# A change to a kernel

A Trainium2 kernel in Tile for eight cores. Each change is traced through the code before it is run; then its result is given, and at the end why.

## The inputs

From the reference program:

~~~python
D_MODEL = 2048
BATCH = 1
SEQ = 256
DEPTH = 2
PLE_DIM = 256
EPS = 1e-6
QBLK = 128
NEG_INF = -1e30
BIG = 1e6
NSA_HEADS = 8
NSA_KV = 2
NSA_GROUP = NSA_HEADS // NSA_KV
NSA_HD = 128
CMP_STRIDE = 16
CMP_LEN = 2 * CMP_STRIDE
SEL_LEN = 64
SEL_TOPK = 16
WIN = 512
N_BRANCH = 3
DIFF_HEADS = 8
DIFF_QK = 64
DIFF_V = 2 * DIFF_QK
A_Q = NSA_HEADS * NSA_HD
A_KV = NSA_KV * NSA_HD
A_GATE = NSA_HEADS * N_BRANCH
B_QK = DIFF_HEADS * 2 * DIFF_QK
B_V = DIFF_HEADS * DIFF_V
ATTN_IN = A_Q + 6 * A_KV + A_GATE + 2 * B_QK + B_V
MIX_OUT = A_Q + B_V
LRU_W = D_MODEL
LRU_BLOCKS = 8
LRU_BW = LRU_W // LRU_BLOCKS
CONV_W = 4
LRU_C = 8.0
D_FF = -(-8 * D_MODEL // (3 * 256)) * 256
N_ATTN = (DEPTH + 1) // 2
N_REC = DEPTH // 2
kernel_name = "hybrid_nsa_diff_rglru_trunk"
~~~

The reference program's inputs, by name, type and shape, before any split over the cores:

~~~text
x: bfloat16 [1, 256, 2048]
p: bfloat16 [2, 1, 256, 256]
g_mix: bfloat16 [2, 2048]
g_ffn: bfloat16 [2, 2048]
g_ple: bfloat16 [2, 2048]
g_final: bfloat16 [2048]
w_in_attn: bfloat16 [1, 2048, 5656]
cmp_pe_k: bfloat16 [1, 32, 128]
cmp_w1_k: bfloat16 [1, 32, 128, 128]
cmp_w2_k: bfloat16 [1, 128, 128]
cmp_pe_v: bfloat16 [1, 32, 128]
cmp_w1_v: bfloat16 [1, 32, 128, 128]
cmp_w2_v: bfloat16 [1, 128, 128]
diff_lq1: bfloat16 [1, 64]
diff_lk1: bfloat16 [1, 64]
diff_lq2: bfloat16 [1, 64]
diff_lk2: bfloat16 [1, 64]
diff_subln: bfloat16 [1, 8, 128]
w_out_attn: bfloat16 [1, 2048, 2048]
w_in_rec: bfloat16 [1, 2048, 4096]
conv_w: bfloat16 [1, 4, 2048]
conv_b: bfloat16 [1, 2048]
lru_wa: bfloat16 [1, 8, 256, 256]
lru_ba: bfloat16 [1, 2048]
lru_wx: bfloat16 [1, 8, 256, 256]
lru_bx: bfloat16 [1, 2048]
lru_lambda: bfloat16 [1, 2048]
w_out_rec: bfloat16 [1, 2048, 2048]
w_ffn_gate: bfloat16 [2, 2048, 5632]
w_ffn_up: bfloat16 [2, 2048, 5632]
w_ffn_down: bfloat16 [2, 5632, 2048]
w_ple_proj: bfloat16 [2, 256, 2048]
w_ple_gate: bfloat16 [2, 2048, 2048]
~~~

## The kernel

This version passes the check below. Parts that the changes do not touch are left out, as marked.

~~~python
import contextlib
import concourse.bass as bass
from concourse import mybir
A8 = ("core_a", "core_b", "hbm")
BF = mybir.dt.bfloat16
HF = mybir.dt.float16
F32 = mybir.dt.float32
I32 = mybir.dt.int32
ACT = mybir.ActivationFunctionType
ALU = mybir.AluOpType
AX = mybir.AxisListType
RG = [list(range(8))]
EPS = 1e-6
NEG = -1e30
def input_shard_spec():
    return {
        "p": (None, None, None, None),
        "g_ffn": (None, A8),
        "g_ple": (None, A8),
        "g_final": (A8,),
        "cmp_pe_k": (None, A8, None),
        "cmp_w1_k": (None, A8, None, None),
# ... lines 23 to 40 left out
def kernel(tc, ins, outs):
    nc = tc.nc
    V, S, PE, GP, SY = nc.vector, nc.scalar, nc.tensor, nc.gpsimd, nc.sync
    es = contextlib.ExitStack()
    with es:
        cst = es.enter_context(tc.sbuf_pool(name="cst", bufs=1))
        wk = es.enter_context(tc.sbuf_pool(name="wk", bufs=2))
        wk1 = es.enter_context(tc.sbuf_pool(name="wk1", bufs=1))
# ... lines 49 to 51 left out
        def acc():
            return pacc.tile([128, 4, 128], F32, name="acc")
        smp = psm.tile([128, 2, 128], F32, name="small")
        def small():
            return smp[:, 0, :]
        def trp(n, dt=BF):
            return ptr.tile([128, 8, 128], dt, name="trp" if dt == BF else "trh", tag="trp")
# ... lines 59 to 61 left out
        identf = cst.tile([128, 128], F32, name="identf")
# ... lines 63 to 65 left out
        ident = cst.tile([128, 128], BF, name="ident")
        V.tensor_copy(ident[:], identf[:])
        identh = cst.tile([128, 128], HF, name="identh")
        V.tensor_copy(identh[:], identf[:])
        onesf = cst.tile([128, 128], F32, name="onesf")
        V.memset(onesf[:], 1.0)
        onec = cst.tile([128, 1], BF, name="onec")
        V.memset(onec[:], 1.0 / 2048.0)
        cmask = cst.tile([128, 128], BF, name="cmask")
# ... lines 75 to 77 left out
        kneg = cst.tile([128, 2, 15], BF, name="kneg")
        kval = cst.tile([128, 2, 15], F32, name="kval")
# ... lines 80 to 85 left out
        SYNC = mybir.DependencyInfo(mybir.DependencyClass.Sync, mybir.DependencyReason.DATA)
        def ld(out, in_, ahead=2, after=None):
            d = SY.dma_start(out=out, in_=in_)
            if len(issued) >= ahead:
                tc.add_manual_dep(d.ins, issued[-ahead], SYNC, reason="pace")
            if after is not None:
                tc.add_manual_dep(d.ins, after.ins.name, SYNC, reason="pace")
            issued.append(d.ins.name)
        def kview(ap):
            return ap.rearrange("(k p) f -> p k f", p=128)
        xN = cst.tile([128, 2, 2048], BF, name="xN", tag="xN")
        xv = ins["x"][0].rearrange("(h p) d -> p h d", p=128)
        win = kview(ins["w_in_attn"][0])
        gm = cst.tile([16, 128], BF, name="gm")
        S.dma_start(out=gm[:], in_=ins["g_mix"][0].rearrange("(j p) -> j p", p=128))
        wkvg = cst.tile([128, 16, 256], BF, name="wkvg", tag="wkvg")
        st = cst.tile([64, 128], BF, name="st")
        GP.memset(st[:], 0.0)
        lq = cst.tile([128, 4, 64], BF, name="lq")
        xs = cst.tile([128, 2, 256], BF, name="xs")
        wqq = cst.tile([128, 4, 16, 128], BF, name="wqq", tag="wqq")
        w1 = cst.tile([128, 2, 4, 128], BF, name="w1")
        w2 = cst.tile([128, 2, 128], BF, name="w2")
        wo = [cst.tile([128, 16, 256], BF, name="wo0", tag="wo"), None]
        CW = (256, 448)
        wgu = [cst.tile([128, 16, 2, CW[c]], BF, name=f"wgu{c}") for c in range(2)]
        wd = [cst.tile([128, 6, 512], BF, name=f"wd{b}") for b in range(4)]
        wgt = cst.tile([128, 16, 2, 64], BF, name="wgt")
        wpg = [None, None]
        wpp = [cst.tile([128, 2, 256], BF, name="wpp0"), None]
        wax = cst.tile([128, 2, 2, 256], BF, name="wax")
        pN = cst.tile([128, 2, 2, 256], BF, name="pN")
# ... lines 118 to 121 left out
        def stage_rows(r0, n, src, eng):
            eng.dma_start(out=st[r0:r0 + n, :], in_=src)
        OFF = (2584, 3608, 4632, 0)
        def load_q(i, b, after=None, ahead=2):
            ld(wqq[:, i, 8 * b:8 * b + 8], win[:, 8 * b:8 * b + 8, bass.ds(pid_s * 128 + OFF[i], 128)], ahead, after)
# ... lines 127 to 146 left out
        def load_gu(i, c):
            n = 8 - 4 * c
            return [(wgu[c][:, n * b:n * b + n, g, :], kview(ins[nm][i])[:, n * b:n * b + n, 256 * c:256 * c + CW[c]])
                    for b in range(2 + 2 * c) for g, nm in enumerate(("w_ffn_gate", "w_ffn_up"))]
        def load_dn(i):
            dn = ins["w_ffn_down"][i]
            out = [(wd[b][:, 0:5, :], dn[0:640, 512 * b:512 * b + 512].rearrange("(k p) f -> p k f", p=128)) for b in range(4)]
            return out + [(wd[b][64:128, 5, :], dn[640:704, 512 * b:512 * b + 512]) for b in range(4)]
        def load_ple(i):
            wpg[i] = cst.tile([128, 16, 256], BF, name=f"wpg{i}", tag="wpg")
            return [
                (wpg[i][:, 8 * b:8 * b + 8], kview(ins["w_ple_gate"][i])[:, 8 * b:8 * b + 8]) for b in range(2)]
        def load_wo(i):
            if i:
                wo[1] = cst.tile([128, 16, 256], BF, name="wo1", tag="wo")
                wpp[1] = cst.tile([128, 2, 256], BF, name="wpp1", tag="sel1")
                pend.append((wpp[1][:], kview(ins["w_ple_proj"][1])))
            src = kview(ins["w_out_rec" if i else "w_out_attn"][0])
            return [(wo[i][:, 8 * b:8 * b + 8], src[:, 8 * b:8 * b + 8]) for b in ((0, 1) if i else (1, 0))]
        class Ev:
            def __init__(self):
                self.t = None
            def set(self):
                self.t = D.t
        class Driver:
            def __init__(self, start):
                self.free = {e: start for e in ("PE", "V", "A", "Q", "D")}
                self.res = {"acc": 5, "trp": 2, "small": 1}
                self.threads, self.n, self.t, self.now = [], 0, start, 0.0
                self.loaded = 75.0
            def spawn(self, gen, pri, t=None):
                self.n += 1
                th = {"r": self.t if t is None else t, "p": pri, "n": self.n, "g": gen, "q": None, "l": 0.2}
                self.threads.append(th)
                self.fetch(th)
            def fetch(self, th):
                self.t = th["r"]
                try:
                    th["q"] = next(th["g"])
                except StopIteration:
                    self.threads.remove(th)
            def start_of(self, th):
                q = th["q"]
                if isinstance(q, tuple):
                    return max(th["r"] + (th["l"] if q[0] != "PE" else 0.0), self.free.get(q[0], 0.0))
                if isinstance(q, str):
                    return max(th["r"], self.now) if self.res[q] else None
                if isinstance(q, float):
                    return max(th["r"], q)
                q = q if isinstance(q, list) else [q]
                if any(e.t is None for e in q):
                    return None
                return max([th["r"]] + [e.t for e in q])
            def step(self):
                best = None
                for th in self.threads:
                    t = self.start_of(th)
                    if t is not None and (best is None or (t, th["p"], th["n"]) < best[0]):
                        best = ((t, th["p"], th["n"]), th)
                if best is None:
# ... lines 207 to 211 left out
                if isinstance(q, tuple):
                    if q[0] == "PE" and t - self.free["PE"] > 0.4:
                        for _ in range(int((t - self.free["PE"]) * WARM / 0.09)):
                            PE.matmul(smp[:, 1, :], ident[:], ident[:], start=True, stop=True)
# ... lines 216 to 221 left out
            def run(self):
                while self.threads:
                    self.step()
        WARM = 0.5
        D = Driver(13.0)
        def free(res):
            D.res[res] += 1
        def v(n):
            return ("V", (64 + n) / 960)
        def a(n):
            return ("A", 0.19 + n / 1200)
        def mms(ops, step=8, cost=0.064):
            for i in range(0, len(ops), step):
                part = ops[i:i + step]
                yield ("PE", cost * len(part))
                for o, l, r, st_, sp in part:
                    PE.matmul(o, l, r, start=st_, stop=sp)
# ... lines 239 to 254 left out
        def newton(x, h, key):
            y = wk1.tile([128, 1], F32, name=f"nw_y{key}{h}")
            q = wk1.tile([128, 1], F32, name=f"nw_q{key}{h}")
            yield v(1)
            V.tensor_scalar(out=y[:].bitcast(I32), in0=x.bitcast(I32), scalar1=-0.5, scalar2=1597463007.0, op0=ALU.mult, op1=ALU.add)
            for c in (-3.0, -12.0):
                yield v(64)
                V.scalar_tensor_tensor(out=q[:], in0=y[:], scalar=y[:, 0:1], in1=x, op0=ALU.mult, op1=ALU.mult)
                yield v(1)
                V.scalar_tensor_tensor(out=y[:], in0=q[:], scalar=c, in1=y[:], op0=ALU.add, op1=ALU.mult)
            return y
        def newton_now(x):
            y = None
            g = newton(x, 0, "x")
            try:
                while True:
                    next(g)
            except StopIteration as e:
                y = e.value
            return y
        gmp = trp(1)
        PE.transpose(gmp[:, 0, 0:16], gm[:], ident[0:16, 0:16])
        gmc = cst.tile([128, 16], F32, name="gmc")
        V.tensor_copy(gmc[:], gmp[:, 0, 0:16])
        jk = cst.tile([128, 2, 2048], HF, name="jk", tag="wpg")
        ssx = cst.tile([128, 2], F32, name="ssx")
        X1 = [cst.tile([128, 16, 128], HF, name=f"X1{h}", tag=f"X1{h}") for h in range(2)]
        for h in range(2):
            S.activation(jk[:, h, :], xN[:, h, :], ACT.Square, accum_out=ssx[:, h:h + 1])
        def x_norm(h):
            vx = wk.tile([128, 1], F32, name="vx")
            V.tensor_scalar(out=vx[:], in0=ssx[:, h:h + 1], scalar1=1.0 / 2048, scalar2=EPS, op0=ALU.mult, op1=ALU.add)
            y = newton_now(vx[:])
            for b in range(2):
                c = slice(1024 * b, 1024 * b + 1024)
                V.tensor_scalar(out=jk[:, h, c], in0=xN[:, h, c], scalar1=y[:, 0:1], scalar2=0.0625, op0=ALU.mult, op1=ALU.mult)
        def x_trans(h):
            tps = [trp(8, HF) for b in range(2)]
            for b in range(2):
                for k in range(8):
                    kk = b * 8 + k
                    PE.transpose(tps[b][:, k, :], jk[:, h, kk * 128:(kk + 1) * 128], identh[:])
            V.tensor_tensor(out=X1[h][:, 0:8, :], in0=tps[0][:],
                            in1=gmc[:, 0:8].unsqueeze(2).broadcast_to([128, 8, 128]), op=ALU.mult)
            for k in range(3, 8):
                S.activation(X1[h][:, 8 + k, :], tps[1][:, k, :], ACT.Copy, scale=gmc[:, 8 + k:9 + k])
            V.tensor_tensor(out=X1[h][:, 8:11, :], in0=tps[1][:, 0:3, :],
                            in1=gmc[:, 8:11].unsqueeze(2).broadcast_to([128, 3, 128]), op=ALU.mult)
# ... lines 303 to 306 left out
        H = [cst.tile([128, 2, 128], F32, name=f"H{h}") for h in range(2)]
        G = [[cst.tile([128, 8, 256], BF, name=f"G{h}{i}") for i in range(2)] for h in range(2)]
        KV = [cst.tile([128, 8, 195], HF, name=f"KV{h}") for h in range(2)]
        ZR = cst.tile([128, 8, 60], F32, name="ZR")
        SS = [[cst.tile([128, 8, 1], F32, name=f"SS{h}{i}") for i in range(6)] for h in range(2)]
        gi = [1, 1]
        def nextbuf(h):
            gi[h] ^= 1
            return G[h][gi[h]]
# ... lines 316 to 319 left out
        dq = [cst.tile([128, 128], HF, name=f"dq{h}") for h in range(2)]
        qa = [cst.tile([128, 128], HF, name=f"qa{h}") for h in range(2)]
        dk = cst.tile([128, 2, 128], HF, name="dk")
        dv = cst.tile([128, 2, 128], HF, name="dv")
        OS = [cst.tile([128, 2, 128], BF, name=f"OS{h}") for h in range(2)]
        rawT = cst.tile([128, 4, 272], HF, name="rawT")
        sel = [cst.tile([128, 4, 128], HF, name=f"sel{h}") for h in range(2)]
        KT = cst.tile([128, 2, 2, 128], HF, name="KT")
        gg = [cst.tile([128, 3], F32, name=f"gg{h}") for h in range(2)]
        vc = cst.tile([128, 128], HF, name="vc")
        Pc = cst.tile([128, 2, 128], HF, name="Pc")
        HID = [cst.tile([128, 6, 128], BF, name=f"HID{h}") for h in range(2)]
        xsel = cst.tile([128, 2, 2, 15, 4], HF, name="xsel")
        zs = cst.tile([128, 60], F32, name="zs")
        kcT = cst.tile([128, 15], HF, name="kcT")
        col = cst.tile([128, 64], F32, name="col")
        subl = cst.tile([128, 1], F32, name="subl")
        lm = cst.tile([128, 8], F32, name="lm")
# ... lines 338 to 342 left out
        E = {}
        R = {}
        def ev(*key):
            if key not in E:
                E[key] = Ev()
            return E[key]
        kcp = []
        def st_kv():
            for h in range(2):
# ... lines 352 to 356 left out
                kvs = wk1.tile([128, 195], HF, name=f"kvs{h}")
# ... lines 358 to 360 left out
                E[("kv", h)] = yield from gather(KV[h][:], kvs[:], 195)
                ev("kvsent", h).set()
        def st_small():
            yield 15.0
# ... lines 365 to 370 left out
            free("trp")
            ev("col").set()
            V.tensor_scalar(out=subl[:], in0=col[:, 44:45], scalar1=0.05, scalar2=None, op0=ALU.mult)
            for i in range(2):
                yield ("V", 0.3)
                lj = wk1.tile([128, 64], F32, name="lj")
# ... lines 377 to 382 left out
            V.tensor_scalar(out=lm[:, 5:6], in0=lm[:, 4:5], scalar1=-0.2, scalar2=None, op0=ALU.add)
            ev("lam").set()
        QT = {0: 13.9, 1: 18.6, 3: 22.0, 2: 25.4}
        def st_proj():
            for i in (0, 1, 3, 2):
# ... lines 388 to 390 left out
                for h in range(2):
                    if i == 0 and h == 1:
                        yield 14.3
                    ops = []
# ... lines 395 to 397 left out
                    yield from mms(ops, 8, 0.068)
                    D.spawn(st_projout(i, h, ps), 1)
        def st_projout(i, h, ps):
            yield 0.0
# ... lines 402 to 413 left out
            if h == 1:
                free("acc")
                if i == 2:
                    load_rec()
            ev("q", i, h).set()
        def st_prep(h):
            yield ev("kvsent", h)
# ... lines 421 to 429 left out
            free("trp")
            ev("raw", h).set()
            yield v(128)
            V.tensor_copy(sel[h][:], kvf[:, 512:1536].rearrange("p (u x) -> p u x", u=4)[:, :, bass.ds(grp_v * 128, 128)])
            yield v(3)
            gt = wk1.tile([128, 3], F32, name=f"gt{h}")
# ... lines 436 to 445 left out
            free("trp")
            ev("KT", h).set()
            yield v(3)
            V.tensor_scalar(out=gg[h][:], in0=gt[:], scalar1=0.5, scalar2=0.5, op0=ALU.mult, op1=ALU.add)
            ev("gg", h).set()
        def st_cmp():
            yield [ev("raw", 0), ev("raw", 1), ev("col")]
# ... lines 453 to 467 left out
            z = cst.tile([128, 2, 15], F32, name="z")
            zt = cst.tile([128, 2, 15], F32, name="zt")
# ... lines 470 to 481 left out
            gz = cst.tile([128, 2, 15], HF, name="gz")
# ... lines 483 to 490 left out
            V.tensor_scalar(out=kcT[:], in0=ps[:, 0, 0:15], scalar1=0.5, scalar2=None, op0=ALU.mult)
            ev("kcT").set()
            yield v(128)
            V.tensor_scalar(out=vc[0:15, :], in0=ps[0:15, 1, :], scalar1=0.5, scalar2=None, op0=ALU.mult)
            free("acc")
            ev("vc").set()
        def scores(h, c, lhs, rhs, P, mx, sm, done):
            yield "acc"
            ps = acc()
# ... lines 500 to 509 left out
            free("acc")
            done.set()
        def st_diff(h):
            nk = 128 * (h + 1)
            mx = wk1.tile([128, 2], F32, name=f"mxd{h}")
            sm = wk1.tile([128, 2], F32, name=f"smd{h}")
            P = wk1.tile([128, 2, 128 * (h + 1)], HF, name=f"Pd{h}", tag=f"gs{h}")
            yield [ev("q", 0, h)] + [ev("q", 1, kt) for kt in range(h + 1)]
            done = [Ev(), Ev()]
            for c in range(2):
                D.spawn(scores(h, c, lambda c: dq[h][64 * c:64 * c + 64, :], lambda c, kt: dk[64 * c:64 * c + 64, kt, :],
                               P, mx, sm, done[c]), 1 + h)
            yield done + [ev("lam")]
            rc = wk1.tile([128, 2], F32, name=f"rcd{h}")
            yield v(2)
# ... lines 525 to 537 left out
            PT = wk1.tile([128, 2, 128], HF, name=f"PTd{h}", tag=f"dg{h}")
# ... lines 539 to 545 left out
            oj = wk1.tile([128, 128], F32, name=f"oj{h}", tag=f"ts{h}")
            so = wk1.tile([128, 1], F32, name=f"so{h}")
# ... lines 548 to 552 left out
            ob = wk1.tile([128, 128], BF, name=f"ob{h}")
# ... lines 554 to 563 left out
            E[("od", h)] = yield from gather(G[h][1][:, :, 128:256], OS[h][:, 1, :], 128)
            ev("odsent", h).set()
        def st_nsa(h):
            nk = 128 * (h + 1)
            mx = wk1.tile([128, 3], F32, name=f"mxn{h}")
            sm = wk1.tile([128, 3], F32, name=f"smn{h}")
            P = wk1.tile([128, 2, 128 * (h + 1)], HF, name=f"Pn{h}", tag=f"th{h}")
            yield [ev("q", 3, h)] + [ev("KT", kt) for kt in range(h + 1)]
            done = [Ev(), Ev()]
            for c in range(2):
                D.spawn(scores(h, c, lambda c: qa[h][:], lambda c, kt: KT[:, c, kt, :], P, mx, sm, done[c]), 2 + h)
            yield done + [ev("gg", h)]
            rc = wk1.tile([128, 3], F32, name=f"rcn{h}")
            yield v(2)
# ... lines 578 to 591 left out
            PT = wk1.tile([128, 5, 128], HF, name=f"PTn{h}")
# ... lines 593 to 603 left out
            sc = wk1.tile([128, 15], F32, name=f"sc{h}")
# ... lines 605 to 607 left out
            yield a(15)
            S.activation(sc[:], sc[:], ACT.Exp, accum_out=sm[:, 2:3])
            yield v(1)
            V.reciprocal(rc[:, 2:3], sm[:, 2:3])
            yield v(1)
            V.tensor_tensor(out=rc[:, 2:3], in0=rc[:, 2:3], in1=gg[h][:, 0:1], op=ALU.mult)
            yield v(70)
            V.scalar_tensor_tensor(out=Pc[:, h, 0:15], in0=sc[:], scalar=rc[:, 2:3], in1=kval[:, h, :], op0=ALU.mult, op1=ALU.mult)
            yield "trp"
            yield ("PE", 0.12)
            tp = trp(1, HF)
            PE.transpose(tp[:, 0, :], Pc[:, h, :], identh[:])
            yield v(64)
            V.tensor_copy(PT[:, n, :], tp[:, 0, :])
            free("trp")
            yield ev("vc")
            yield "acc"
            yield ("PE", 0.11 * (n + 1))
            ps = acc()
            m = 0
            for c in range(2):
                for kt in range(h + 1):
                    PE.matmul(ps[:, 0, :], sel[kt][:, 2 * c + 1, :], PT[:, m, :], start=(m == 0), stop=False)
                    m += 1
            PE.matmul(ps[:, 0, :], vc[:], PT[:, n, :], start=False, stop=True)
            yield a(128)
            S.copy(OS[h][:, 0, :], ps[:, 0, :])
            free("acc")
            E[("on", h)] = yield from gather(G[h][1][:, :, 0:128], OS[h][:, 0, :], 128)
            ev("onsent", h).set()
        D.free["PE"] = 11.5
        D.spawn(st_kv(), 0, 11.0)
        while len(kcp) < 2:
            D.step()
        load_q(1, 1, after=kcp[0], ahead=99)
        load_q(3, 0, after=kcp[1], ahead=99)
        load_q(3, 1, ahead=99)
        load_q(2, 0, ahead=99)
        load_q(2, 1, ahead=99)
        SY.dma_start(out=xs[:], in_=xv[:, :, bass.ds(pid_s * 256, 256)])
        for o, i_ in load_wo(0) + load_gu(0, 0) + load_gu(0, 1):
            ld(o, i_)
        SY.dma_start(out=pN[:], in_=ins["p"][:, 0].rearrange("i (h p) d -> p i h d", p=128))
        SY.dma_start(out=wpp[0][:], in_=kview(ins["w_ple_proj"][0]))
        for n_, (o, i_) in enumerate(load_dn(0)):
            if n_ < 4:
                ld(o, i_)
            else:
                SY.dma_start(out=o, in_=i_)
        for o, i_ in load_ple(0):
            ld(o, i_)
        def load_rec():
            wir_ = cst.tile([128, 16, 2, 256], BF, name="wir", tag="wqq")
            R["wir"] = wir_
            wrv = kview(ins["w_in_rec"][0])
            for g in range(2):
                for b in range(2):
                    ld(wir_[:, 8 * b:8 * b + 8, g, :], wrv[:, 8 * b:8 * b + 8, bass.ds(pid_s * 256 + 2048 * g, 256)])
            SY.dma_start(out=wax[:, 0], in_=kview(ins["lru_wa"][0, 0]))
            SY.dma_start(out=wax[:, 1], in_=kview(ins["lru_wx"][0, 0]))
        D.spawn(st_proj(), 3)
        D.spawn(st_small(), 2)
        for h in range(2):
            D.spawn(st_prep(h), 0)
            D.spawn(st_diff(h), 1 + h)
            D.spawn(st_nsa(h), 2 + h)
        D.spawn(st_cmp(), 1)
        pend = []
        def pump(n, after):
            for _ in range(min(n, len(pend))):
                o, i_ = pend.pop(0)
                D.loaded = max(D.loaded, D.t) + 1.0
                ld(o, i_, 3 if o.shape[0] == 128 else 99, after)
        pT = {}
        PP = [[cst.tile([128, 2, 128], BF, name=f"PP{i}{h}") for h in range(2)] for i in range(2)]
        lt = cst.tile([128, 12], F32, name="lt")
        hb = cst.tile([128, 4], F32, name="hb")
        ssi = [0, 0]
        PUMP = [0, 0, 13, 0, 10, 14, 12, 99, 0, 0]
        counts = {}
        def halved(part):
            return [(o[:, q], i_[:, q]) for o, i_ in part
                    for q in ((slice(0, o.shape[1] // 2), slice(o.shape[1] // 2, o.shape[1])) if len(o.shape) > 2 and o.shape[1] > 2 else (slice(None),))]
        def once_both(key, fn):
            counts[key] = counts.get(key, 0) + 1
            if counts[key] == 2:
                fn()
        def run_now(gen):
            for _ in gen:
                pass
        def publish(h, gcol, pub, pri, final=False, pre=None):
            buf = nextbuf(h)
            pub["buf"] = buf
            hg = wk1.tile([128, 2, 128], BF, name=f"hg{h}")
            for j in range(2):
                yield from pre(j)
                if j == 1:
                    D.spawn(norm(h, pub, final), pri)
                yield v(128)
                V.tensor_scalar(out=hg[:, j, :], in0=H[h][:, j, :], scalar1=col[:, gcol + j:gcol + j + 1], scalar2=None, op0=ALU.mult)
                if final:
                    if j == 0:
                        hn = wk1.tile([128, 2, 128], BF, name=f"hn{h}", tag=f"us{h}")
                    yield "trp"
                    yield ("PE", 0.11)
                    tp = trp(1)
                    PE.transpose(tp[:, 0, :], hg[:, j, :], ident[:])
                    yield v(128)
                    V.tensor_copy(hn[:, j, :], tp[:, 0, :])
                    free("trp")
                    if j == 1:
                        yield pub["sse"]
                    e = yield from gather(buf[:, :, j * 128:(j + 1) * 128], hn[:, j, :], 128)
                else:
                    e = yield from gather(buf[:, :, j * 128:(j + 1) * 128], hg[:, j, :], 128)
                pub[j].t = e.t
        def add_acc(h, j, ps, last):
            yield v(128)
            V.tensor_tensor(out=H[h][:, j, :], in0=H[h][:, j, :], in1=ps, op=ALU.add)
            if last:
                free("acc")
        def norm(h, pub, final):
            sq = wk1.tile([128, 2, 128], BF, name=f"sq{h}")
            yield a(256)
            S.activation(sq[:], H[h][:], ACT.Square)
            yield "small"
            yield ("PE", 0.06)
            ps = small()
            for j in range(2):
                PE.matmul(ps[:, 0:1], sq[:, j, :], onec[:], start=(j == 0), stop=(j == 1))
            ssend = wk1.tile([128, 1], F32, name=f"ssend{h}")
            yield v(1)
            fed = V.tensor_scalar(out=ssend[:], in0=ps[:, 0:1], scalar1=EPS / 8, scalar2=None, op0=ALU.add)
            free("small")
            sb = SS[h][ssi[h]]
            ssi[h] += 1
            e = yield from gather(sb[:], ssend[:], 2)
            pub["sse"].set()
            if not final:
                pump(PUMP.pop(0), fed)
            yield e
            vx = wk1.tile([128, 1], F32, name=f"vx{h}")
            yield v(8)
            V.reduce_sum(vx[:], sb[:].rearrange("p r o -> p (r o)"), axis=AX.X)
            y = yield from newton(vx[:], h, "n")
            if final:
                pub["y"] = y
            else:
                dg = wk1.tile([128, 128], F32, name=f"dg{h}")
                yield v(128)
                V.tensor_scalar(out=dg[:], in0=identf[:], scalar1=y[:, 0:1], scalar2=0.0625, op0=ALU.mult, op1=ALU.mult)
                yield "small"
                yield ("PE", 0.25)
                ps = small()
                PE.matmul(ps, onesf[:], dg[:], start=True, stop=True)
                rb = wk1.tile([128, 128], F32, name=f"rb{h}")
                yield v(128)
                V.tensor_copy(rb[:], ps)
                free("small")
                pub["rb"] = rb
            pub["rbe"].set()
        def newpub():
            return {0: Ev(), 1: Ev(), "rbe": Ev(), "sse": Ev()}
        def out_proj0(h, pub, pri):
            yield ev("odsent", h)
            yield E[("od", h)]
            yield "acc"
            ps = acc()
            for jj in (1, 0):
                yield ev("odsent" if jj else "onsent", h)
                yield E[("od" if jj else "on", h)]
                for j in range(2):
                    yield from mms([(ps[:, j, :], wo[0][:, jj * 8 + r, j * 128:(j + 1) * 128],
                                     G[h][1][:, r, jj * 128:(jj + 1) * 128], r == 0 and jj == 1 and j == 0, r == 7 and jj == 0 and j == 1)
                                    for r in range(8)])
            once_both("wo", lambda: pend.extend(halved(load_wo(1))))
            yield from publish(h, 18, pub, pri, pre=lambda j: add_acc(h, j, ps[:, j, :], j == 1))
        def dense(pub, ps, ws):
            buf = pub["buf"]
            for j in range(2):
                yield pub[j]
                for q, w in enumerate(ws):
                    yield from mms([(ps[:, q, :], w(2 * r + j), buf[:, r, j * 128:(j + 1) * 128], j == 0 and r == 0 and q == 0,
                                     j == 1 and r == 7 and q == len(ws) - 1) for r in range(8)])
        def gu(t, g):
            if t is None:
                return lambda k: wgt[:, k].rearrange("p g f -> p (g f)")
            if t < 2:
                return lambda k: wgu[0][:, k, g, t * 128:t * 128 + 128]
            return lambda k: wgu[1][:, k, g, t * 128 - 256:t * 128 - 128]
        def act_pair(h, t0, ps, pub, done):
            yield pub["rbe"]
            rb = pub["rb"]
            rbb = rb[:].unsqueeze(1).broadcast_to([128, 2, 128])
            gs = wk1.tile([128, 2, 128], F32, name=f"gs{h}")
            th = wk1.tile([128, 2, 128], F32, name=f"th{h}")
            us = wk1.tile([128, 2, 128], BF, name=f"us{h}")
            sl = wk1.tile([128, 2, 128], BF, name=f"sl{h}")
            yield v(256)
            V.tensor_tensor(out=gs[:], in0=ps[:, 0:2, :], in1=rbb, op=ALU.mult)
            yield v(256)
            V.scalar_tensor_tensor(out=us[:], in0=ps[:, 2:4, :], scalar=0.5, in1=rbb, op0=ALU.mult, op1=ALU.mult)
            free("acc")
            yield a(256)
            S.activation(th[:], gs[:], ACT.Tanh, scale=0.5)
            yield v(256)
            V.scalar_tensor_tensor(out=sl[:], in0=th[:], scalar=1.0, in1=gs[:], op0=ALU.add, op1=ALU.mult)
            yield v(128)
            V.tensor_tensor(out=HID[h][:, t0:t0 + 2, :], in0=us[:], in1=sl[:], op=ALU.mult)
            done.set()
        def act_4a(h, pa, pub, done):
            yield pub["rbe"]
            rb = pub["rb"]
            gs = wk1.tile([128, 128], F32, name=f"gs4{h}")
            th = wk1.tile([128, 128], F32, name=f"th4{h}")
            sl = wk1.tile([128, 128], BF, name=f"sl4{h}")
            ts = wk1.tile([128, 128], F32, name=f"ts{h}")
            tl = wk1.tile([128, 128], F32, name=f"tl{h}")
            yield v(128)
            V.tensor_tensor(out=ts[:], in0=pa[:, 1, :], in1=rb[:], op=ALU.mult)
            yield v(128)
            V.tensor_tensor(out=gs[:], in0=pa[:, 0, :], in1=rb[:], op=ALU.mult)
            free("acc")
            yield a(128)
            S.activation(tl[0:64, :], ts[0:64, :], ACT.Tanh, scale=0.5)
            yield a(128)
            S.activation(th[:], gs[:], ACT.Tanh, scale=0.5)
            yield v(128)
            V.scalar_tensor_tensor(out=ts[0:64, :], in0=tl[0:64, :], scalar=1.0, in1=ts[0:64, :], op0=ALU.add, op1=ALU.mult)
            yield v(128)
            V.scalar_tensor_tensor(out=sl[:], in0=th[:], scalar=1.0, in1=gs[:], op0=ALU.add, op1=ALU.mult)
            yield a(128)
            S.activation(tl[64:128, :], ts[0:64, :], ACT.Copy, scale=0.5)
            yield v(128)
            V.tensor_tensor(out=HID[h][64:128, 5, :], in0=ts[64:128, :], in1=tl[64:128, :], op=ALU.mult)
            pub["sl4"] = sl
            done.set()
        def act_4b(h, pb, pub, dep, done):
            yield [dep, pub["rbe"]]
            us = wk1.tile([128, 128], BF, name=f"us4{h}")
            yield v(128)
            V.scalar_tensor_tensor(out=us[:], in0=pb[:, 0, :], scalar=0.5, in1=pub["rb"][:], op0=ALU.mult, op1=ALU.mult)
            free("acc")
            yield v(96)
            V.tensor_tensor(out=HID[h][:, 4, :], in0=us[:], in1=pub["sl4"][:], op=ALU.mult)
            done.set()
        evs = []
        def evac(dst, src, b, done):
            if b in (1, 2):
                yield a(512)
                evs.append(S.copy(dst, src))
            else:
                yield v(512)
                evs.append(V.tensor_copy(dst, src))
            free("acc")
            done.set()
        def ffn(h, i, pub, pri, nxt):
            yield pub[0]
            done = [Ev() for _ in range(4)]
            for g0 in range(2):
                if i == 0:
                    yield [43.0, 53.6][g0]
                yield "acc"
                ps = acc()
                yield from dense(pub, ps, [gu(2 * g0 + t, g) for t, g in ((0, 0), (1, 0), (0, 1), (1, 1))])
                D.spawn(act_pair(h, 2 * g0, ps, pub, done[g0]), pri - 1)
                if i == 0 and g0 == 0:
                    once_both("gu0", lambda: pend.extend(halved(load_gu(1, 0))))
            assert i == 0 or len(pend) <= 16
            if h == 0:
                yield v(1100)
                V.tensor_copy(wgt[:], wgu[1][:, :, :, 384:448])
            yield "acc"
            pa = acc()
            yield from dense(pub, pa, [gu(4, 0), gu(None, None)])
            D.spawn(act_4a(h, pa, pub, done[2]), pri - 1)
            yield "acc"
            pb = acc()
            yield from dense(pub, pb, [gu(4, 1)])
            D.spawn(act_4b(h, pb, pub, done[2], done[3]), pri - 1)
            if i == 0:
                once_both("gu1", lambda: pend.extend(halved(load_gu(1, 1))))
            yield done[:2]
            assert i == 0 or len(pend) <= 4
            snd = cst.tile([128, 2, 8, 128], BF, name="snd", tag=f"X1{h}")
            ab = nextbuf(h)
            got = []
            for j in range(2):
                sent = [Ev(), Ev()]
                for b in range(2):
                    yield "acc"
                    ps = acc()
                    if i == 0 and j == 0:
                        yield 63.0
                    for ks in ((0, 1, 2, 3), (5, 4)):
                        ops = []
                        for m in range(4):
                            c0 = (2 * (4 * b + m) + j) * 128
                            ops += [(ps[:, m, :], wd[c0 // 512][:, k, c0 % 512:c0 % 512 + 128], HID[h][:, k, :],
                                     k == 0 and m == 0, k == 4 and m == 3) for k in ks]
                        if ks[0]:
                            yield done
                        yield from mms(ops)
                    D.spawn(evac(snd[:, j, 4 * b:4 * b + 4, :].rearrange("p s f -> p (s f)"),
                                 ps[:].rearrange("p a b -> p (a b)"), 2 * j + b, sent[b]), 0)
                if j == 0:
                    D.spawn(sender(h, ab, snd, j, sent, got), 0)
                else:
                    if i == 0:
                        once_both("dn", lambda: pend.extend(halved(load_dn(1))))
                    yield sent
                    e = yield from gather(ab[:, :, 128:256], snd[:, 1], 128, True)
                    got.append(e)
            def summed(j):
                yield got[j]
                yield "acc"
                ps = acc()
                yield from mms([(ps[:, 0, :], ident[:], ab[:, r, j * 128:(j + 1) * 128], r == 0, r == 7) for r in range(8)])
                yield from add_acc(h, j, ps[:, 0, :], True)
            pub = newpub()
            yield from publish(h, 22 + 2 * i, pub, h, pre=summed)
            yield pub[0]
            yield "acc"
            ps = acc()
            ww = wpg[i]
            yield from dense(pub, ps, [(lambda j: lambda k: ww[:, k, j * 128:(j + 1) * 128])(j) for j in range(2)])
            if i == 0:
                once_both("ple", load_ple1)
            yield pub["rbe"]
            zz = wk1.tile([128, 2, 128], F32, name=f"zz{h}", tag=f"gs{h}")
            yield v(256)
            V.tensor_tensor(out=zz[:], in0=ps[:, 0:2, :], in1=pub["rb"][:].unsqueeze(1).broadcast_to([128, 2, 128]), op=ALU.mult)
            free("acc")
            yield a(256)
            S.activation(zz[:], zz[:], ACT.Tanh, scale=0.5)
            yield ev("PP", i, h)
            yield v(256)
            V.scalar_tensor_tensor(out=zz[:], in0=zz[:], scalar=1.0, in1=PP[i][h][:], op0=ALU.add, op1=ALU.mult)
            def gated(j):
                yield v(128)
                V.tensor_tensor(out=H[h][:, j, :], in0=H[h][:, j, :], in1=zz[:, j, :], op=ALU.add)
            nxt.append(gated)
        def sender(h, ab, snd, j, sent, got):
            yield sent
            e = yield from gather(ab[:, :, 0:128], snd[:, 0], 128, True)
            got.append(e)
        def load_ple1():
            pend.extend(halved(load_ple(1)))
        def ple_proj(i):
            if i == 0:
                yield 57.0
            else:
                yield [ev("PP", 0, 1), ev("xb", 0)]
            if i == 0:
                for l in range(2):
                    yield "trp"
                    yield ("PE", 0.4)
                    tp = trp(4)
                    for h in range(2):
                        for d in range(2):
                            PE.transpose(tp[:, d * 2 + h, :], pN[:, l, h, d * 128:(d + 1) * 128], ident[:])
                    pT[l] = cst.tile([128, 2, 2, 128], BF, name=f"pT{l}")
                    yield v(512)
                    V.tensor_copy(pT[l][:].rearrange("p d h t -> p (d h) t"), tp[:, 0:4, :])
                    free("trp")
                dcv = cst.tile([128, 8, 128], HF, name="dcv", tag="pN")
                R["dcv"] = dcv
                for q in range(8):
                    yield ("Q", 0.35)
                    GP.tensor_scalar(out=dcv[:, q, :], in0=identh[:], scalar1=col[:, 28 + q:29 + q], scalar2=None, op0=ALU.mult)
            for h in range(2):
                yield "acc"
                ps = acc()
                yield from mms([(ps[:, j, :], wpp[i][:, d, j * 128:(j + 1) * 128], pT[i][:, d, h, :], d == 0, d == 1)
                                for j in range(2) for d in range(2)])
                yield a(256)
                S.activation(PP[i][h][:], ps[:, 0:2, :], ACT.Copy, scale=0.5)
                free("acc")
                ev("PP", i, h).set()
        def rec_consts():
            yield [ev("col"), ev("kcT")]
            yield 48.0
            yield ("V", 0.1)
            R["xb"] = cst.tile([128, 2, 260], HF, name="xb", tag="rawT")
            R["hs"] = cst.tile([128, 2, 256], F32, name="hs", tag="w1")
            V.memset(R["xb"][:, :, 0:3], 0.0)
            yield a(2)
            S.activation(lt[:, 0:2], col[:, 42:44], ACT.Abs)
            yield a(2)
            S.activation(lt[:, 2:4], lt[:, 0:2], ACT.Exp, scale=-1.0)
            yield v(2)
            V.tensor_scalar(out=lt[:, 2:4], in0=lt[:, 2:4], scalar1=1.0, scalar2=None, op0=ALU.add)
            yield ("A", 2.8)
            S.activation(lt[:, 4:6], lt[:, 2:4], ACT.Ln)
            S.activation(lt[:, 0:2], lt[:, 2:4], ACT.Exp)
            yield v(2)
            V.tensor_scalar(out=lt[:, 6:8], in0=col[:, 42:44], scalar1=-1.0, scalar2=0.0, op0=ALU.mult, op1=ALU.max)
            yield v(2)
            V.tensor_tensor(out=lt[:, 4:6], in0=lt[:, 4:6], in1=lt[:, 6:8], op=ALU.add)
            yield v(2)
            V.tensor_scalar(out=lt[:, 8:10], in0=lt[:, 4:6], scalar1=-4.0, scalar2=None, op0=ALU.mult)
            yield v(2)
            V.tensor_scalar(out=lt[:, 10:12], in0=lt[:, 4:6], scalar1=4.0, scalar2=None, op0=ALU.mult)
            yield v(2)
            V.tensor_scalar(out=hb[:], in0=col[:, 38:42], scalar1=0.5, scalar2=None, op0=ALU.mult)
        def rec(h, pub):
            wir = R["wir"]
            xb, hs = R["xb"], R["hs"]
            t0 = 128 * h
            blk = lambda g, j: (lambda k: wir[:, k, g, j * 128:(j + 1) * 128])
            yield pub[0]
            yield "acc"
            px = acc()
            yield from dense(pub, px, [blk(0, j) for j in range(2)])
            gdone = Ev()
            D.spawn(gelu(h, pub, blk, gdone), h)
            yield pub["rbe"]
            rbb = pub["rb"][:].unsqueeze(1).broadcast_to([128, 2, 128])
            yield v(256)
            V.tensor_tensor(out=xb[:, :, 3 + t0:131 + t0], in0=px[:, 0:2, :], in1=rbb, op=ALU.mult)
            free("acc")
            ev("xb", h).set()
            tmp = cst.tile([128, 5, 2, 128], F32, name="tmp", tag="xN" if h == 0 else "wkvg")
            xc, aa, a2 = (tmp[:, i] for i in range(3))
            th = tmp[:, 3:5].rearrange("p a b c -> p (a b) c")
            xcb = wk1.tile([128, 2, 128], BF, name=f"xcb{h}")
            if h == 1:
                yield ev("xb", 0)
            yield "acc"
            pc = acc()
            dcv = R["dcv"]
            for j in range(2):
                yield from mms([(pc[:, j, :], dcv[:, 2 * w + j, :], xb[:, j, t0 + w:t0 + w + 128], w == 0, w == 3) for w in range(4)])
            for j in range(2):
                yield a(128)
                S.activation(xcb[:, j, :], pc[:, j, :], ACT.Identity, bias=col[:, 36 + j:37 + j])
            D.spawn(conv_out(xc, pc), 6)
            yield "acc"
            gp = acc()
            yield from mms([(gp[:, 2 * w + j, :], wax[:, w, d, j * 128:(j + 1) * 128], xcb[:, d, :], d == 0, d == 1)
                            for w in range(2) for j in range(2) for d in range(2)])
            for q in range(2):
                yield a(128)
                S.activation(th[:, q, :], gp[:, q, :], ACT.Tanh, scale=0.5, bias=hb[:, q:q + 1])
            for j in range(2):
                yield a(128)
                S.activation(aa[:, j, :], th[:, j, :], ACT.Exp, scale=lt[:, 8 + j:9 + j], bias=lt[:, 8 + j:9 + j])
                yield a(128)
                S.activation(th[:, j, :], th[:, j, :], ACT.Tanh, scale=lt[:, 10 + j:11 + j], bias=lt[:, 10 + j:11 + j])
            for q in range(2, 4):
                yield a(128)
                S.activation(th[:, q, :], gp[:, q, :], ACT.Tanh, scale=0.5, bias=hb[:, q:q + 1])
            free("acc")
            yield v(256)
            V.tensor_tensor(out=a2, in0=aa, in1=aa, op=ALU.mult)
            yield v(256)
            V.scalar_tensor_tensor(out=a2, in0=a2, scalar=1.0, in1=th[:, 0:2, :], op0=ALU.add, op1=ALU.mult)
            yield v(256)
            V.scalar_tensor_tensor(out=xc, in0=th[:, 2:4, :], scalar=1.0, in1=xc, op0=ALU.add, op1=ALU.mult)
            yield gdone
            yield ("A", 2.7)
            S.activation(a2, a2, ACT.Sqrt, scale=0.25)
            yield v(256)
            V.tensor_tensor(out=xc, in0=xc, in1=a2, op=ALU.mult)
            ro = wk1.tile([128, 2, 128], BF, name=f"ro{h}", tag=f"sl{h}")
# ... lines 1073 to 1076 left out
            for j in range(2):
                init = 0.0 if h == 0 else hs[:, j, t0 - 1:t0]
                yield v(240)
                V.tensor_tensor_scan(hs[:, j, t0:t0 + 128], aa[:, j, :], xc[:, j, :], init, ALU.mult, ALU.add)
                yield v(128)
                fed = V.scalar_tensor_tensor(out=ro[:, j, :], in0=hs[:, j, t0:t0 + 128], scalar=0.5, in1=R[("yb", h)][:, j, :], op0=ALU.mult, op1=ALU.mult)
                e = yield from gather(buf[:, :, j * 128:(j + 1) * 128], ro[:, j, :], 128)
                es_.append(e)
            ev("hs", h).set()
            return buf, es_
        def conv_out(xc, pc):
            for j in range(2):
                yield v(128)
                V.tensor_scalar(out=xc[:, j, :], in0=pc[:, j, :], scalar1=col[:, 36 + j:37 + j], scalar2=None, op0=ALU.add)
            free("acc")
        def gelu(h, pub, blk, done):
            yield "acc"
            py = acc()
            yield from dense(pub, py, [blk(1, j) for j in range(2)])
            yield pub["rbe"]
            yb = wk1.tile([128, 2, 128], F32, name=f"yb{h}", tag=f"th{h}")
            gl = wk1.tile([128, 2, 128], F32, name=f"gl{h}", tag=f"gs{h}")
# ... lines 1099 to 1111 left out
            R[("yb", h)] = yb
            done.set()
        def out_proj1(h, buf, es_, pub, pri):
            yield es_[0]
            yield "acc"
            ps = acc()
            for jj in range(2):
                yield es_[jj]
                for j in range(2):
                    yield from mms([(ps[:, j, :], wo[1][:, 2 * r + jj, j * 128:(j + 1) * 128],
                                     buf[:, r, jj * 128:(jj + 1) * 128], r == 0 and jj == 0 and j == 0, r == 7 and jj == 1 and j == 1)
                                    for r in range(8)])
            yield from publish(h, 20, pub, pri, pre=lambda j: add_acc(h, j, ps[:, j, :], j == 1))
        def main(h):
            yield 27.0
# ... lines 1127 to 1137 left out
            nxt = []
            D.spawn(wrap(ffn(h, 0, pub, 6 + h, nxt), e), 6 + h)
            yield e
            pub = newpub()
# ... lines 1142 to 1146 left out
            nxt = []
            D.spawn(wrap(ffn(h, 1, pub, 6 + h, nxt), e), 6 + h)
            yield e
            pub = newpub()
            yield from publish(h, 26, pub, h, True, pre=nxt[0])
            yield [pub[0], pub[1], pub["rbe"]]
            fo = cst.tile([128, 2048], BF, name="fo", tag=f"X1{h}")
            src = pub["buf"][:].rearrange("p r f -> p (r f)")
# ... lines 1155 to 1159 left out
        def wrap(gen, e):
            yield from gen
            e.set()
        D.spawn(rec_consts(), 9)
        D.spawn(ple_proj(0), 2)
        D.spawn(ple_proj(1), 2)
        for h in range(2):
            D.spawn(main(h), h)
        D.run()
~~~

## The check

Each version is built for the chip and then run in the instruction-level simulator with its race detector on. The run must end, and the outputs must be finite and agree with the reference within bounds. A version can fail by a data race, a semaphore race, a deadlock, NaN or inf, wrong values, a read of memory that it has not written, or a refusal by the build. The simulator fills memory that was never written with NaN and refuses most reads of bytes that still belong to an earlier tile. Tile gives a tile its slot at its first write; tiles of one tag take their slots in the order in which the code first writes them, while other ready work may be reordered; a deadlock over slots is found when the kernel is built.

## Change 1, to the kernel above

~~~diff
--- before.py
+++ after.py
@@ -795,8 +795,8 @@
             if t < 2:
                 return lambda k: wgu[0][:, k, g, t * 128:t * 128 + 128]
             return lambda k: wgu[1][:, k, g, t * 128 - 256:t * 128 - 128]
-        def act_pair(h, t0, ps, pub, done):
-            yield pub["rbe"]
+        def act_pair(h, t0, ps, pub, dep, done):
+            yield [pub["rbe"]] + dep
             rb = pub["rb"]
             rbb = rb[:].unsqueeze(1).broadcast_to([128, 2, 128])
             gs = wk1.tile([128, 2, 128], F32, name=f"gs{h}")
@@ -861,22 +861,29 @@
                 evs.append(V.tensor_copy(dst, src))
             free("acc")
             done.set()
+        def tails(i, tdone):
+            if i == 0:
+                yield 53.4
+            yield ("V", 0.65)
+            assert i == 0 or len(pend) <= 16
+            V.tensor_copy(wgt[:], wgu[1][:, :, :, 384:448])
+            tdone.set()
         def ffn(h, i, pub, pri, nxt):
             yield pub[0]
             done = [Ev() for _ in range(4)]
+            tdone = ev("tail", i)
             for g0 in range(2):
+                if h == 0 and g0 == i:
+                    D.spawn(tails(i, tdone), -1)
                 if i == 0:
                     yield [43.0, 53.6][g0]
                 yield "acc"
                 ps = acc()
                 yield from dense(pub, ps, [gu(2 * g0 + t, g) for t, g in ((0, 0), (1, 0), (0, 1), (1, 1))])
-                D.spawn(act_pair(h, 2 * g0, ps, pub, done[g0]), pri - 1)
+                D.spawn(act_pair(h, 2 * g0, ps, pub, done[:g0], done[g0]), pri - 1)
                 if i == 0 and g0 == 0:
                     once_both("gu0", lambda: pend.extend(halved(load_gu(1, 0))))
-            assert i == 0 or len(pend) <= 16
-            if h == 0:
-                yield v(1100)
-                V.tensor_copy(wgt[:], wgu[1][:, :, :, 384:448])
+            yield tdone
             yield "acc"
             pa = acc()
             yield from dense(pub, pa, [gu(4, 0), gu(None, None)])
~~~

### Trace

1. The hunks in order.
- `act_pair` gains a parameter `dep`, and its first wait becomes `yield [pub["rbe"]] + dep`. It touches tags `gs{h}`, `th{h}`, `us{h}`, `sl{h}` (pool `wk1`, one slot each), the PSUM tile `ps` and `HID[h]`.
- A new generator `tails(i, tdone)` holds the copy `wgu[1][:, :, :, 384:448]` to `wgt`, with the `<= 16` assertion.
- `ffn` takes `tdone = ev("tail", i)`, spawns `tails` when `h == 0 and g0 == i`, passes `done[:g0]`, and replaces the inline assertion and copy with `yield tdone`.

2. The arguments of `act_pair`. There is one call site, `act_pair(h, 2 * g0, ps, pub, done[:g0], done[g0])`: six arguments for the six parameters `h, t0, ps, pub, dep, done`. For g0=0, `dep` is `[]` and the wait is `[rbe]`. For g0=1 it is `[rbe, done[0]]`. `start_of` accepts a list: `if any(e.t is None for e in q): return None`. Both kinds of entry are `Ev` objects, so the type is right.

3. Can the second pair wait for ever? It waits on `done[0]`, set at the end of the first pair's `act_pair`. That generator yields only `rbe` and V or A tuples. `rbe` comes from `norm`, which asks for "small", PE and V, never for "acc". The second pair keeps its "acc" count during the wait, and five exist, but nothing on the path to `done[0]` asks for one. The cycle does not form.

4. What the wait does to slots. Both pairs of one h write `gs{h}`, `th{h}`, `us{h}`, `sl{h}`, one slot per tag. The first pair's last reads are `in0=us[:], in1=sl[:]` into `HID[h][:, 0:2, :]`, just before `done.set()`. The second pair's first write of `gs` is therefore emitted after every reader of the first pair's tiles. Tag order per h is gs, th, us, sl twice over, without interleaving. `act_4a` uses `gs4`, `th4`, `sl4`, `ts`, `tl`, and `act_4b` uses `us4`, so they do not meet these four slots. `zz`, which shares `gs{h}`, comes after `yield done` in the down projection, hence after both pairs. The slot hazard is smaller than before.

5. Who writes `wgt` before its first read? The readers are the `gu(None, None)` matmuls inside `dense(pub, pa, ...)`. Both h=0 and h=1 now pass `yield tdone` before it. `tdone.set()` follows `V.tensor_copy(wgt[:], ...)`. `ev("tail", i)` returns one object per i to both threads, so h=1 sees the same event. Even if h=1 runs ahead, its read is emitted after the copy, and Tile records the read-after-write. The line `yield tdone` closes this.

6. Is `tails` spawned once per layer? For i=0: h=0 at g0=0. For i=1: h=0 at g0=1. h=1 never spawns. In each case the spawn precedes h=0's own `yield tdone`. For i=0 the first yield is the float 53.4, handled by `isinstance(q, float)`; then comes a tuple on "V", as other threads yield. The middle of `step` is left out, but the tuple has the printed form that the rest uses. `tails` needs no "acc" and waits on no event, so it always ends and sets the event.

7. Layer 0 source bytes. The copy reads columns 384 to 447 of `wgu[1]`, which has `CW[1] = 448` columns. These are filled by `load_gu(0, 1)`, issued through `ld` before `D.run()`, hence before the copy in program order. The transfers fill 4 k-blocks of 4 times 2 gates, which is all 16 by 2. If the data lands late, V waits on its queue; could a DMA then wait on V work behind the copy? The loads are earlier in program order and go to buffers not used before, so they depend only on earlier work. This ends as a possible stall only.

8. Overwriting `wgu[1]` for layer 1. `load_gu(1, 1)` enters `pend` only through `once_both("gu1", ...)`, after both threads have emitted `pb`, and so after both passed `tdone`. The layer 0 copy is therefore emitted before any layer 1 DMA into `wgu[1]`, and Tile orders the write after the read.

9. Layer 1 source bytes: does the earlier place of the copy come before some pumped load? Counts of `pend`: wpp1 1 and wo1 2 halved to 4, total 5; gu(1,0) 4 halved to 8; gu(1,1) 8 halved to 16; dn 4 halved to 8 plus 4 two-dimensional, 12; ple 2 halved to 4. The total is 45. With at most 16 left, only dn and ple (12 + 4) remain, because `pend.pop(0)` is first in, first out. So the assertion proves that all of gu(1,1) is emitted, provided that dn and ple were appended behind it, all 45 entries.

10. Does the assertion hold at the new place? `PUMP` gives 0, 0, 13, 0, 10, 14, 12, 99. By the third norm at least wo and gu(1,0), 13 entries, are queued; 13 go out. The fifth and sixth send 10 and 14, a sum of 37, leaving 8 of 45. The seventh empties the rest. The publishes in `main` are partly left out, yet `rec` takes a `pub` and waits for its `rbe`, which fits two norms there. `tails(1)` starts after h=0's first layer 1 `dense`, which comes after `out_proj1`'s publish. Eight or fewer remain even if the last norm has not pumped, so the assertion is met without needing the second group.

11. Overwriting `wgt` in layer 1 while h=1 still has a layer 0 read to emit? `tails(1)` is spawned after h=0 passed its layer 0 down projection, PLE, recurrence, `out_proj1` and one layer 1 group. h=1's layer 0 `pa` would have to lag by that whole chain. The emission is earlier than before by one dense group of 64 matmuls, about 4 µs in the driver's cost. Also, the 37 pumped entries include gu(1,1), and those exist only after both `pb`. The margin is wide, though part of the schedule lies in left-out lines of `main`.

12. Operands and neighbours. The copy is the same bf16 SBUF to SBUF instruction with shape `[128, 16, 2, 64]` on both sides. No PSUM, semaphore or new tile is added. The removed inline block's order is replaced by `tdone`; the later `len(pend) <= 4` assertion stays, after the same publish. The driver's times shift slightly, but its resource counts stay balanced: each `acc` still has one `free`.

13. Forecast. No fault was found. The riskiest new access is the layer 1 write of `wgt` at its earlier place; its source is closed by `assert i == 0 or len(pend) <= 16` with the count of 8, and its readers by `yield tdone`. What remains is the left-out driver timing. The version is expected to pass.

Verdict before the run: it passes the check (chance of passing: 90 in 100).

### Result

The version passed the check.

## Why change 1 passed

A near version deadlocked:

~~~text
concourse.bass_interp.DeadlockException: Deadlock detected!
Tile gs0_2473 (needed by I-2488, InstTensorTensor from kernel.py::807) is waiting for a slot of tag 'gs0' (without tag= or offset=, a tile's tag is its name) of pool 'wk1' (bufs=1); all of that tag's slots are held by gs0_2407.
If the tiles on a line above must be live at the same time, raise bufs= for their tag or give some of them another tag.
Core 0, ins I-2497, InstTensorScalarPtr from kernel.py::1087 deadlocked waiting for instruction I-2488, InstTensorTensor from kernel.py::807 to start in instruction I-2497
[cut]
~~~

From that version to this one:

~~~diff
--- before.py
+++ after.py
@@ -796,6 +796,6 @@
                 return lambda k: wgu[0][:, k, g, t * 128:t * 128 + 128]
             return lambda k: wgu[1][:, k, g, t * 128 - 256:t * 128 - 128]
-        def act_pair(h, t0, ps, pub, done):
-            yield pub["rbe"]
+        def act_pair(h, t0, ps, pub, dep, done):
+            yield [pub["rbe"]] + dep
             rb = pub["rb"]
             rbb = rb[:].unsqueeze(1).broadcast_to([128, 2, 128])
@@ -881,5 +881,5 @@
                 ps = acc()
                 yield from dense(pub, ps, [gu(2 * g0 + t, g) for t, g in ((0, 0), (1, 0), (0, 1), (1, 1))])
-                D.spawn(act_pair(h, 2 * g0, ps, pub, done[g0]), pri - 1)
+                D.spawn(act_pair(h, 2 * g0, ps, pub, done[:g0], done[g0]), pri - 1)
                 if i == 0 and g0 == 0:
                     once_both("gu0", lambda: pend.extend(halved(load_gu(1, 0))))
~~~

The easy place to break is the pair of `act_pair` threads of one h. `gs{h}`, `th{h}`, `us{h}` and `sl{h}` come from `wk1`, opened with `bufs=1`, and both pairs write all four tags. The rule comes from the code and the message: a second `gs0` gets its slot only when the first is released.

In the near version `act_pair` waits on `yield pub["rbe"]` alone. The driver could then emit the second pair's first `gs` write before the first pair's remaining readers. Its message fits: I-2488, a tensor-tensor in `act_pair`, needs `gs0` while `gs0_2407` holds the only slot, and I-2497 waits for I-2488 to start. The holder is the other pair of the same layer: of the tiles with that tag only `act_pair`'s is named `gs0`, and between the two layers `zz` takes the slot under its own name. The full cycle is not printed.

Now `yield [pub["rbe"]] + dep` with `done[:g0]` makes the second pair wait for `done[0]`. That is set only after `in0=us[:], in1=sl[:]`, so every access of the first pair precedes the second `gs` write.

The old kernel had no such wait. It was protected by timing: its wgt copy came after both groups' `dense`. `tails` claims V between them, which likely delayed the first pair.

On a chip. No chip run of this version is shown, and a pass in the simulator leaves that open.

The trace in hindsight. The forecast was right, and step 4 decided it: the second pair's first `gs` write follows every reader of the first pair.

Step 4 is false in one detail: "Tag order per h is gs, th, us, sl". Slots go by first write, which is `gs`, `us`, `th`, `sl`; the `tile()` calls have the quoted order. The conclusion stands. The step also rated the hazard only "smaller than before", not as the build deadlock shown.

The recount agrees: 5 + 8 + 16 + 12 + 4 = 45 entries, 13 + 10 + 14 = 37 pumped, 8 left.

Step 3's list for `norm` omits its A tuple, `yield a(256)`, and its `gather`; neither asks for "acc" in the lines printed. That step relies on `gather`, whose definition is left out, and steps 10 and 11 on `main`, which is partly left out. The pass settles, for the simulator, their doubts on the cycle, the assertion and layer 1's `wgt` overwrite.

To carry over. When a change moves work in time between two threads that write the same one-slot tags, check that an explicit event makes the second thread's first write follow the first thread's last read, as `done[0]` does here.
